# A change to a kernel

A Trainium2 kernel in raw Bass. Each change is traced through the code before it is run; then its result is given, and at the end why.

## The inputs

From the reference program:

~~~python
D_MODEL = 1024
BATCH = 1
SEQ = 256
DEPTH = 2
N_MIXERS = 2
N_HEADS = 16
HEAD_DIM = D_MODEL // N_HEADS
MOBA_BLOCK = 256
MOBA_TOPK = 3
Q_CHUNK = 128
POOL_WINDOWS = (2, 4, 8, 16)
N_POOL_GROUPS = len(POOL_WINDOWS)
POOL_GROUP_DIM = D_MODEL // N_POOL_GROUPS
D_FF = ((8 * D_MODEL // 3 + 127) // 128) * 128
N_ATTN_LAYERS = (DEPTH + N_MIXERS - 1) // N_MIXERS
N_POOL_LAYERS = DEPTH // N_MIXERS
EPS = 1e-6
NEG = -1e30
kernel_name = "hybrid_moba_pool_macaron"
_drawn_inputs = setup_inputs
def setup_inputs(seed: int = 0) -> dict:
    key = jax.random.key(seed)
    ks = jax.random.split(key, 11)
    f32 = jnp.float32
    x = jax.random.normal(ks[0], (BATCH, SEQ, D_MODEL), f32)
    ln_gains = 1.0 + 0.02 * jax.random.normal(ks[1], (DEPTH, 3, D_MODEL), f32)
    ffn_w_gate = jax.random.normal(ks[2], (DEPTH, 2, D_MODEL, D_FF), f32) * D_MODEL ** -0.5
    ffn_w_up = jax.random.normal(ks[3], (DEPTH, 2, D_MODEL, D_FF), f32) * D_MODEL ** -0.5
    ffn_w_down = jax.random.normal(ks[4], (DEPTH, 2, D_FF, D_MODEL), f32) * D_FF ** -0.5
    attn_w_qkv = jax.random.normal(ks[5], (N_ATTN_LAYERS, D_MODEL, 3 * D_MODEL), f32) * D_MODEL ** -0.5
    attn_w_o = jax.random.normal(ks[6], (N_ATTN_LAYERS, D_MODEL, D_MODEL), f32) * D_MODEL ** -0.5
    pool_w = jax.random.normal(ks[7], (N_POOL_LAYERS, N_POOL_GROUPS, POOL_GROUP_DIM, POOL_GROUP_DIM), f32) * POOL_GROUP_DIM ** -0.5
    pool_scale = 1.0 + 0.1 * jax.random.normal(ks[8], (N_POOL_LAYERS, D_MODEL), f32)
    final_gain = 1.0 + 0.02 * jax.random.normal(ks[9], (D_MODEL,), f32)
    return {"x": x, "ln_gains": ln_gains, "ffn_w_gate": ffn_w_gate, "ffn_w_up": ffn_w_up,
            "ffn_w_down": ffn_w_down, "attn_w_qkv": attn_w_qkv, "attn_w_o": attn_w_o,
            "pool_w": pool_w, "pool_scale": pool_scale, "final_gain": final_gain}
def setup_inputs(seed=0):
    import zlib
    import numpy as np
    out = dict(_drawn_inputs(seed))
    spreads = {}
    factors = {}
    for name, (base, spread) in spreads.items():
        noise = np.random.default_rng([zlib.crc32(name.encode()), seed]).standard_normal(out[name].shape)
        drawn = base * np.exp(spread * noise) if base else spread * noise
        out[name] = __import__('jax').numpy.asarray(drawn.astype(out[name].dtype))
    for name, factor in factors.items():
        out[name] = (out[name] * factor).astype(out[name].dtype)
    return out
~~~

## The kernel

This version passes the check below. Parts that the changes do not touch are left out, as marked.

~~~python
from contextlib import ExitStack
import concourse.bass as bass
from concourse import mybir
def build_trunk(nc, x_in, ln_gains, w_gate, w_up, w_down, w_qkv, w_o, pool_w, pool_scale, final_gain, out):
    f32 = mybir.dt.float32
    f32r = mybir.dt.float32r
    ALU = mybir.AluOpType
    ACT = mybir.ActivationFunctionType
    AX = mybir.AxisListType
    P = 128
    SEQ, D = x_in.shape[1], x_in.shape[2]
    F = w_gate.shape[3]
    DC = D // P
    FC = F // P
    TT = SEQ // P
    DB = DC // 2
    GW = 256
    GM = GW // P
    GROUPS = F // GW
# ... lines 20 to 23 left out
    WINDOWS = (2, 4, 8, 16)
    NPG = len(WINDOWS)
    EPS = 1e-6
# ... lines 27 to 32 stand in the diff
    assert F % GW == 0 and SEQ == 2 * P and GM * D == ROWS and D % (2 * P) == 0
    GU_TILES = 2 * GROUPS
    DOWN_TILES = DB * len(DOWN_CHUNKS)
    FFN_TILES = GU_TILES + DOWN_TILES
    ATT_TILES = 4 * QUADS
    COUNTS = 3 + 3 * NPG
    CONSTS = COUNTS + 1 + 5 + NPG * 3 * TT
    FFN0, ATT0, FFN1 = 0, FFN_TILES, FFN_TILES + ATT_TILES
    FFN2 = FFN1 + FFN_TILES
    POOL0 = FFN2 + FFN_TILES
    FFN3 = POOL0 + 1
    TILES = FFN3 + FFN_TILES
    FFN_BASE = (FFN0, FFN1, FFN2, FFN3)
    FFN_NORM = (0, 2, 3, 5)
    NEXT_NORM = (1, 3, 4, 6)
# ... lines 48 to 51 left out
    def down_bank(f, d):
        return (gu_half(f, GROUPS) + d) % 8
    def stats_bank(norm):
        return {0: 7, 1: 4, 2: 7, 3: 3, 4: 4, 5: 7, 6: 0}[norm]
    ctx = ExitStack()
    with ctx:
        def sb(name, shape, dt=f32):
            return ctx.enter_context(nc.sbuf_tensor(name, shape, dt))
        def sem(name):
            return ctx.enter_context(nc.semaphore(name))
        raw = sb("raw", [P, RAW, ROWS])
        w_hi = sb("w_hi", [P, SPL, ROWS], f32r)
        w_lo = sb("w_lo", [P, SPL, ROWS], f32r)
        x = sb("x", [P, DC, SEQ])
        xg = sb("xg", [P, DC, 2, SEQ], f32r)
# ... lines 67 to 73 stand in the diff
        sq_sum = sb("sq_sum", [P, SEQ])
        mean = sb("mean", [P, SEQ + TT])
        rms_sq = sb("rms_sq", [P, SEQ + TT])
        rstd = sb("rstd", [P, SEQ + TT])
        rstd_t = rstd[:, 0:SEQ]
        rstd_p = rstd[:, SEQ:SEQ + TT]
        half_rstd = sb("half_rstd", [P, SEQ])
        y_sb = sb("y_sb", [P, 2, SEQ])
        scratch = sb("scratch", [P, 4, GM * SEQ])
        g_sb, s_sb, u_sb, h_sb = [scratch[:, c, :].rearrange("p (m t) -> p m t", m=GM) for c in range(4)]
# ... lines 84 to 91 left out
        sq = soft[:, :, :, :].rearrange("p a b c -> p (a b c)")[:, 0:DC * SEQ].rearrange("p (d t) -> p d t", d=DC)
# ... lines 93 to 98 left out
        x_tok = band[:, :, :, :].rearrange("p (t g) s c -> p t (g s c)", t=TT)
        psum = ctx.enter_context(nc.psum_tensor("psum", [P, 8, 2 * SEQ], f32))
# ... lines 101 to 104 left out
        def main_part(b, count):
            return psum[:, b:b + count, 0:SEQ]
        def corr_part(b, count):
            return psum[:, b:b + count, SEQ:2 * SEQ]
# ... lines 109 to 116 stand in the diff
        half_lo = sem("half_lo")
        warm = sem("warm")
        piece_lo = sem("piece_lo")
        consts_built = sem("consts_built")
        hi_split = sem("hi_split")
        lo_split = sem("lo_split")
        tile_used = sem("tile_used")
        gate_corr = sem("gate_corr")
        gate_sum = sem("gate_sum")
        gate_scaled = sem("gate_scaled")
# ... lines 127 to 132 stand in the diff
        y_done = sem("y_done")
        y_corr = sem("y_corr")
        y_sum = sem("y_sum")
        y_scaled = sem("y_scaled")
        x_T = sem("x_T")
        x_T_last = sem("x_T_last")
# ... lines 139 to 144 stand in the diff
        sq_done = sem("sq_done")
        sq_added = sem("sq_added")
        sq_sum_done = sem("sq_sum_done")
# ... lines 148 to 153 left out
        gains_T = sem("gains_T")
        gains_done = sem("gains_done")
# ... lines 156 to 174 left out
        gate_v = w_gate.rearrange("l s (k p) f -> l s p k f", p=P)
# ... lines 176 to 205 left out
        def wait_pair(eng, norm, c):
# ... lines 207 to 211 left out
            elif norm == 2:
                if c < DB - 1:
                    eng.wait_ge(wo_pair, c + 1)
                else:
                    eng.wait_ge(tile_used, FFN1)
# ... lines 217 to 219 left out
                else:
                    eng.wait_ge(pooled, 1)
        block = ctx.enter_context(nc.Block())
# ... lines 223 to 231 stand in the diff
                dst = raw[:, n % RAW, 0:tile_size(n)]
                sp.dma_start(dst_shape(dst), src).then_inc(raw_loaded[n % RAW], 16)
            def cols(dst):
                return dst.rearrange("p (k f) -> p k f", f=GW)
            def rows(dst):
                return dst.rearrange("p (m d) -> p m d", m=GM)
            def ffn(f, layer, side):
                n0 = FFN_BASE[f]
# ... lines 240 to 259 stand in the diff
                    load(ATT0 + 3 * j + s, cols, qkv_v[0][:, :, s * D + j * GW:s * D + (j + 1) * GW])
            for j in range(QUADS):
                load(ATT0 + 3 * QUADS + j, rows, wo_v[0][:, j])
# ... lines 263 to 267 left out
            for t in range(TT):
                sp.wait_ge(out_scaled_dve, t + 1)
                sp.dma_start(out_v[:, t, D // 2:D], x_tok[:, t, D // 2:D]).then_inc(out_written, 16)
            sp.wait_ge(out_written, 2 * 16 * TT)
        @block.gpsimd
        def _(pool):
# ... lines 274 to 310 left out
        def _(pe):
            def weights(n):
                pe.wait_ge(lo_split, n + 1)
            def mm(out, stationary, moving, start=False, stop=False):
                return nc.tensor.matmul(out, stationary, moving, start=start, stop=stop, skip_group_check=True)
            def passes(out, hi, lo, rhi, rlo, start, stop):
# ... lines 317 to 330 stand in the diff
                    last.then_inc(stats_done, 1)
# ... lines 332 to 339 stand in the diff
            def out_transposes(d):
                pe.wait_ge(xn_done, max(d + 1, 5))
                for t in range(TT):
                    last = nc.tensor.transpose(psum[:, 4 + 2 * t + d // 4, (d % 4) * P:(d % 4 + 1) * P],
                                               xn[:, d, t * P:(t + 1) * P], ident[:, :])
                if d == DC - 1:
                    last.then_inc(out_T, 1)
            def ffn(f):
                n0, norm, g0 = FFN_BASE[f], FFN_NORM[f], f * GROUPS
                def column_chunks(j, side, ks):
                    n = n0 + 2 * j + side
                    b = gu_half(f, j) + GM * side
# ... lines 352 to 371 stand in the diff
                            pe.wait_ge(inv_mean_done, norm + 1)
                        column_chunks(j, side, range(DC))
                def down(pair):
                    for part, chunks in enumerate(DOWN_CHUNKS):
                        n = down_tile(f, pair, part)
                        weights(n)
# ... lines 378 to 394 stand in the diff
                        if f == 3 and pair == DB - 1 and part < len(DOWN_CHUNKS) - 1:
                            for d in ((0, 1, 2, 3), (4, 5))[part]:
                                out_transposes(d)
                                if d % 2:
# ... lines 399 to 409 stand in the diff
                        pe.wait_ge(x_done, DC * norm + 4)
                    column_chunks(0, 0, range(EARLY))
                    column_chunks(0, 1, range(EARLY))
                    column_chunks(0, 0, range(EARLY, DC))
# ... lines 414 to 417 left out
                pe.wait_ge(gate_sum, g0 + GROUPS - 1)
                pe.wait_ge(up_sum, g0 + GROUPS - 1)
                down(0)
                down(1)
                pe.wait_ge(gate_sum, g0 + GROUPS)
# ... lines 423 to 441 stand in the diff
            def column_product(n, b, norm=None, stats_norm=None):
                hi, lo = col_tile(w_hi, n), col_tile(w_lo, n)
                for k in range(DC):
# ... lines 445 to 448 left out
                    for m in range(GM):
                        cols = slice(m * P, (m + 1) * P)
                        last = passes(acc_bank(b)[:, m, :], hi[:, k, cols], lo[:, k, cols], xg_hi[:, k, :],
                                      xg_lo[:, k, :], start=(k == 0 and m == 0), stop=(k == DC - 1))
                last.then_inc(tile_used, 1)
            def row_product(n, src_hi, src_lo, first=False, final=False, halfway=None):
                hi, lo = row_tile(w_hi, n), row_tile(w_lo, n)
                for d in range(DC):
                    if halfway and d == DC // 2:
                        halfway()
                    for m in range(GM):
                        cols = slice(d * P, (d + 1) * P)
                        last = passes(y_acc(d), hi[:, m, cols], lo[:, m, cols], src_hi[:, m, :], src_lo[:, m, :],
# ... lines 462 to 465 left out
            def qkv_tile(j, s, norm=None, stats_norm=None):
# ... lines 467 to 475 left out
                hi, lo = col_tile(w_hi, n), col_tile(w_lo, n)
# ... lines 477 to 493 left out
            def scores(j, half):
# ... lines 495 to 497 left out
                for hh in heads:
                    H = QH * j + hh
# ... lines 500 to 509 left out
            def transposes(j, half):
                for hh in (2 * half, 2 * half + 1):
                    H = QH * j + hh
# ... lines 513 to 518 left out
            def values(j, half):
# ... lines 520 to 525 left out
                for t, toks, cols in ((0, slice(0, SEQ), slice(0, SEQ)), (1, slice(P, SEQ), slice(SEQ, SC))):
                    for hh in heads:
                        last = nc.tensor.matmul(acc_bank(o_bank(j))[head_rows(hh), half, toks],
# ... lines 529 to 557 left out
            pe.wait_ge(x_done, 4 * DC + 4)
            whi = w_hi[:, POOL0 % SPL, :].rearrange("p (g m e) -> p g m e", g=NPG, m=GM)
            wlo = w_lo[:, POOL0 % SPL, :].rearrange("p (g m e) -> p g m e", g=NPG, m=GM)
            for g in range(NPG):
                pe.wait_ge(xg_lo_done, 4 * DC + GM * (g + 1))
                for t in range(TT):
                    toks = slice(t * P, (t + 1) * P)
                    for m in range(GM):
                        k = GM * g + m
                        out = psum[:, g, t * GW:(t + 1) * GW]
# ... lines 568 to 580 stand in the diff
                g, m = d // GM, d % GM
                if m == 0:
                    pe.wait_ge(pool_u_scaled, g + 1)
                reach = P + WINDOWS[g] - 1
                mm(y_acc(d)[:, 0:reach], pool_u[:, g, 0, m * P:(m + 1) * P], band[:, g, 0, 0:reach], start=(d % 2 == 0))
                last = mm(y_acc(d)[:, P:SEQ], pool_u[:, g, 1, m * P:(m + 1) * P], band[:, g, 1, P:SEQ], stop=True)
                if d % 2 and d < DC - 1:
                    last.then_inc(pool_pair, 1)
# ... lines 589 to 596 stand in the diff
                if n >= TILES:
                    return
                act.wait_ge(raw_loaded[n % RAW], 16 * (n // RAW + 1))
                if n >= SPL:
                    act.wait_ge(tile_used, n - SPL + 1)
                size = tile_size(n)
                nc.scalar.activation(w_hi[:, n % SPL, 0:size], raw[:, n % RAW, 0:size], ACT.Copy).then_inc(hi_split, 1)
            def round_chunk(norm, d):
                if norm == 0:
                    wait_pair(act, 0, d // 2)
                    src = y_acc(d)
                else:
                    act.wait_ge(x_done, DC * norm + d + 1)
                    src = x[:, d, :]
                nc.scalar.activation(xg_hi[:, d, :], src, ACT.Copy, scale=gain(norm, d)).then_inc(xg_hi_done, 1)
            def square_x(norm, c):
# ... lines 613 to 619 stand in the diff
                wait_y(act, f, d)
                nc.scalar.activation(y_sb[:, d % 2, :], psum[:, down_bank(f, d), SEQ:2 * SEQ],
                                     ACT.Copy).then_inc(y_corr, 1)
            def gate_up(f):
                n0, g0 = FFN_BASE[f], f * GROUPS
                for j in range(GROUPS):
                    b = gu_half(f, j)
                    act.wait_ge(tile_used, n0 + 2 * j + 1)
                    nc.scalar.activation(g_sb, corr_part(b, GM), ACT.Copy).then_inc(gate_corr, 1)
                    split_hi(n0 + 2 * j + SPL)
                    act.wait_ge(gate_scaled, g0 + j + 1)
                    nc.scalar.activation(s_sb, g_sb, ACT.Silu).then_inc(silu_done, 1)
                    act.wait_ge(tile_used, n0 + 2 * j + 2)
                    nc.scalar.activation(u_sb, corr_part(b + GM, GM), ACT.Copy).then_inc(up_corr, 1)
                    split_hi(n0 + 2 * j + 1 + SPL)
                    act.wait_ge(h_done, g0 + j + 1)
                    nc.scalar.activation(h_all[:, GM * j:GM * (j + 1), 0, :], h_sb, ACT.Copy).then_inc(h_hi_done, 1)
            def finish_chunk(f, d):
# ... lines 638 to 643 stand in the diff
                for pair in range(DB):
                    n = down_tile(f, pair, 0)
                    split_hi(n + SPL)
                    split_hi(n + 1 + SPL)
# ... lines 648 to 660 stand in the diff
                for c in range(DB):
# ... lines 662 to 674 stand in the diff
            act.wait_ge(gains_done, 1)
            for c in range(DB):
                round_chunk(0, 2 * c)
                round_chunk(0, 2 * c + 1)
                act.wait_ge(piece_loaded[c] if c < DB - 1 else raw_loaded[0], 16)
# ... lines 680 to 698 stand in the diff
                nc.scalar.activation(prob[:, b, 0:P], score[:, b, 0:P], ACT.Exp, bias=neg_max[:, b, 0:1],
                                     accum_out=row_sum[:, b, 0:1])
                nc.scalar.activation(prob[:, b, P:SC], score[:, b, P:SC], ACT.Exp, bias=neg_max[:, b, 1:2],
                                     accum_out=row_sum[:, b, 1:2]).then_inc(exp_done, 1)
            def copy_probT(j, hh):
                H = QH * j + hh
                act.wait_ge(probT_done, H + 1)
                nc.scalar.activation(probT[:, H % 2, :], bank(head_bank(j, hh))[:, 0:SC],
                                     ACT.Copy).then_inc(probT_copied, 1)
            split_hi(ATT0 + SPL)
            split_hi(ATT0 + 1 + SPL)
            for j in range(QUADS):
# ... lines 711 to 719 left out
                nc.scalar.activation(o_hi[:, GM * j:GM * (j + 1), :], acc_bank(o_bank(j)),
                                     ACT.Copy).then_inc(o_hi_done, 1)
# ... lines 722 to 726 left out
            down(1)
            root(3)
            gate_up(2)
# ... lines 730 to 743 stand in the diff
            down(3)
            root(6, rstd_p)
            act.wait_ge(out_T, 1)
# ... lines 747 to 751 left out
            for t in range(TT):
                act.wait_ge(out_scaled_act, t + 1)
                act.dma_start(out_v[:, t, 0:D // 2], x_tok[:, t, 0:D // 2]).then_inc(out_written, 16)
        @block.vector
        def _(dve):
            def split_lo(n):
                if n >= TILES:
                    return
                dve.wait_ge(hi_split, n + 1)
                size = tile_size(n)
                nc.vector.tensor_tensor(w_lo[:, n % SPL, 0:size], raw[:, n % RAW, 0:size],
                                        w_hi[:, n % SPL, 0:size].bitcast(f32), ALU.subtract).then_inc(lo_split, 1)
            def rest_chunk(norm, d):
                dve.wait_ge(xg_hi_done, norm * DC + (d + 1 if norm else d // 2 * 2 + 2))
                if norm == 0:
                    wait_pair(dve, 0, d // 2)
                    src = y_acc(d)
                else:
                    dve.wait_ge(x_done, norm * DC + d + 1)
                    src = x[:, d, :]
# ... lines 772 to 774 left out
            def add_squares(norm, c):
                dve.wait_ge(sq_done, norm * DB + c + 1)
                if c > 1:
                    dve.wait_ge(sq_added, FOLDS.index(norm) * (DB - 1) + c - 1)
                nc.vector.tensor_tensor(sq[:, 0:2, :], sq[:, 0:2, :], sq[:, 2 * c:2 * c + 2, :],
                                        ALU.add).then_inc(sq_added, 1)
            def fold_squares(norm):
                dve.wait_ge(sq_added, (FOLDS.index(norm) + 1) * (DB - 1))
                nc.vector.tensor_tensor(sq_sum[:, :], sq[:, 0, :], sq[:, 1, :], ALU.add).then_inc(sq_sum_done, 1)
            steps = [0]
            def newton_step(ins):
# ... lines 786 to 797 stand in the diff
                newton_step(nc.vector.scalar_tensor_tensor(out=rr, in0=rr, scalar=-0.5, in1=m,
                                                           op0=ALU.mult, op1=ALU.mult))
                nc.vector.scalar_tensor_tensor(out=r, in0=rr, scalar=1.5, in1=r,
                                               op0=ALU.add, op1=ALU.mult).then_inc(rstd_done, 1)
                dve.wait_ge(rstd_done, norm + 1)
            rstd_m = rstd_t.unsqueeze(1).broadcast_to([P, GM, SEQ])
            def gate_up(f):
                n0, g0 = FFN_BASE[f], f * GROUPS
                nc.vector.tensor_scalar(half_rstd[:, :], rstd_t, 0.5, None, ALU.mult).then_inc(half_rstd_done, 1)
                for j in range(GROUPS):
                    b = gu_half(f, j)
                    dve.wait_ge(gate_corr, g0 + j + 1)
                    nc.vector.tensor_tensor(g_sb, main_part(b, GM), g_sb, ALU.add).then_inc(gate_sum, 1)
                    dve.wait_ge(gate_sum, g0 + j + 1)
                    nc.vector.tensor_tensor(g_sb, g_sb, rstd_m, ALU.mult).then_inc(gate_scaled, 1)
                    split_lo(n0 + 2 * j + SPL)
# ... lines 814 to 819 stand in the diff
                    dve.wait_ge(h_hi_done, g0 + j + 1)
                    nc.vector.tensor_tensor(h_all[:, GM * j:GM * (j + 1), 1, :], h_sb,
                                            h_all[:, GM * j:GM * (j + 1), 0, :].bitcast(f32),
                                            ALU.subtract).then_inc(h_lo_done, 1)
# ... lines 824 to 838 stand in the diff
                norm = NEXT_NORM[f]
                dve.wait_ge(half_rstd_done, f + 1)
                for pair in range(DB):
# ... lines 842 to 859 left out
            def mixer_boundary(norm, scalar, per_chunk=False):
                for c in range(DB + 1):
                    if c < DB:
                        wait_pair(dve, norm, c)
                        pair = acc_bank(4 + c)
                        xs = x[:, 2 * c:2 * c + 2, :]
                        if per_chunk:
                            for e in range(2):
                                ins = nc.vector.scalar_tensor_tensor(out=xs[:, e, :], in0=pair[:, e, :],
                                                                     scalar=scalar(2 * c + e), in1=xs[:, e, :],
                                                                     op0=ALU.mult, op1=ALU.add)
                        else:
                            ins = nc.vector.scalar_tensor_tensor(out=xs, in0=pair, scalar=scalar, in1=xs,
                                                                 op0=ALU.mult, op1=ALU.add)
                        ins.then_inc(x_done, 2)
                    if c:
                        rest_chunk(norm, 2 * c - 2)
                        rest_chunk(norm, 2 * c - 1)
                for c in range(1, DB):
# ... lines 879 to 885 stand in the diff
                rest_chunk(0, 2 * c + 1)
                piece = slice(2 * c * GW, (2 * c + 2) * GW)
                if c < DB - 1:
                    dve.wait_ge(piece_hi, c + 1)
                else:
# ... lines 891 to 910 stand in the diff
            dve.wait_ge(consts_built, COUNTS)
# ... lines 912 to 919 stand in the diff
                    ins = nc.vector.scalar_tensor_tensor(out=q_sb[:, j % 2], in0=acc_bank(0), scalar=HD ** -0.5,
                                                         in1=rstd_m, op0=ALU.mult, op1=ALU.mult)
                elif s == 1:
# ... lines 923 to 928 left out
            def bias_and_max(j, hh):
                H = QH * j + hh
# ... lines 931 to 953 left out
            for j in range(QUADS):
# ... lines 955 to 969 left out
                nc.vector.tensor_tensor(o_lo[:, GM * j:GM * (j + 1), :], acc_bank(o_bank(j)),
                                        o_hi[:, GM * j:GM * (j + 1), :].bitcast(f32),
                                        ALU.subtract).then_inc(o_lo_done, 1)
# ... lines 973 to 979 left out
            inverse_mean(3)
            refine_rstd(3)
            gate_up(2)
# ... lines 983 to 988 stand in the diff
            split_lo(POOL0 + SPL)
            refine_rstd(5)
# ... lines 991 to 996 left out
            for t in range(TT):
                nc.vector.tensor_scalar(x_tok[:, t, 512:1024], bank(5 + 2 * t), rstd_p[:, t:t + 1], None,
                                        ALU.mult).then_inc(out_scaled_dve, 1)
_INS = ["x", "ln_gains", "ffn_w_gate", "ffn_w_up", "ffn_w_down", "attn_w_qkv", "attn_w_o", "pool_w", "pool_scale",
        "final_gain"]
def kernel(**inputs):
# ... lines 1003 to 1011 left out
    shape = inputs["x"].shape
# ... lines 1013 to 1016 left out
~~~

## The check

Each version is built for the chip and then run in the instruction-level simulator with its race detector on. The run must end, and the outputs must be finite and agree with the reference within bounds. A version can fail by a data race, a semaphore race, a deadlock, NaN or inf, wrong values, a read of memory that it has not written, or a refusal by the build. The simulator fills memory that was never written with NaN and refuses most reads of bytes that still belong to an earlier tile.

## Change 1, to the kernel above

~~~diff
--- before.py
+++ after.py
@@ -27,6 +27,7 @@
     NEG = -1e30
     ROWS = DC * GW
     RAW = 3
+    HALVED = 2
     SPL = 4
     EARLY = 6
     DOWN_CHUNKS = [min(DC, FC - c) for c in range(0, FC, DC)]
@@ -67,7 +68,9 @@
         xg_hi, xg_lo = xg[:, :, 0, :], xg[:, :, 1, :]
         h_all = sb("h_all", [P, FC, 2, SEQ], f32r)
         o_hi, o_lo = h_all[:, 0:DC, 0, :], h_all[:, 0:DC, 1, :]
-        gains_rows = sb("gains_rows", [64, P])
+        NORM_ROWS = 6 * DC
+        gains_rows = sb("gains_rows", [NORM_ROWS, P])
+        late_rows = sb("late_rows", [2 * DC, P])
         gains = sb("gains", [P, 64])
         ident = sb("ident", [P, P])
         ones = sb("ones", [P, P])
@@ -109,8 +112,11 @@
         def y_acc(d):
             return psum[:, 4 + d // 2, (d % 2) * SEQ:(d % 2 + 1) * SEQ]
         raw_loaded = [sem(f"raw_loaded{r}") for r in range(RAW)]
-        consts_loaded = sem("consts_loaded")
-        x_loaded = [sem(f"x_loaded{c}") for c in range(2)]
+        gains_loaded = sem("gains_loaded")
+        x_loaded = [sem(f"x_loaded{c}") for c in range(DB)]
+        half_loaded = [sem(f"half_loaded{n}") for n in range(1, HALVED + 1)]
+        late_loaded = sem("late_loaded")
+        late_T = sem("late_T")
         piece_loaded = [sem(f"piece_loaded{c}") for c in range(DB - 1)]
         piece_hi = sem("piece_hi")
         half_hi = sem("half_hi")
@@ -127,6 +133,7 @@
         silu_done = sem("silu_done")
         up_corr = sem("up_corr")
         up_sum = sem("up_sum")
+        up_scaled = sem("up_scaled")
         h_done = sem("h_done")
         h_hi_done = sem("h_hi_done")
         h_lo_done = sem("h_lo_done")
@@ -139,6 +146,7 @@
         wo_pair = sem("wo_pair")
         pool_pair = sem("pool_pair")
         pooled = sem("pooled")
+        pool_product = sem("pool_product")
         x_done = sem("x_done")
         xg_hi_done = sem("xg_hi_done")
         xg_lo_done = sem("xg_lo_done")
@@ -223,9 +231,6 @@
         @block.sync
         def _(sp):
             x_v = x_in[0].rearrange("(t p) d -> p t d", p=P)
-            def load_x(c):
-                half = slice(c * D // 2, (c + 1) * D // 2)
-                sp.dma_start(x_tok[:, :, half], x_v[:, :, half]).then_inc(x_loaded[c], 16)
             def load(n, dst_shape, src):
                 if n >= RAW:
                     sp.wait_ge(lo_split, n - RAW + 1)
@@ -240,20 +245,26 @@
                 g, u, dn = gate_v[layer, side], up_v[layer, side], down_v[layer, side]
                 for j in range(GROUPS):
                     group = slice(j * GW, (j + 1) * GW)
-                    if n0 + j == FFN0:
-                        for c in range(DB):
-                            if c % 2 == 0:
-                                load_x(c // 2)
-                            pair = slice(2 * c, 2 * c + 2)
-                            sp.dma_start(cols(raw[:, 0, :])[:, pair, :], g[:, pair, group]) \
-                              .then_inc(piece_loaded[c] if c < DB - 1 else raw_loaded[0], 16)
-                    else:
-                        load(n0 + 2 * j, cols, g[:, :, group])
-                    load(n0 + 2 * j + 1, cols, u[:, :, group])
+                    for n, src in ((n0 + 2 * j, g), (n0 + 2 * j + 1, u)):
+                        if n > HALVED:
+                            load(n, cols, src[:, :, group])
+                        elif n > FFN0:
+                            for half in range(2):
+                                ks = slice(half * DC // 2, (half + 1) * DC // 2)
+                                sp.dma_start(cols(raw[:, n, :])[:, ks, :], src[:, ks, group]) \
+                                  .then_inc(raw_loaded[n] if half else half_loaded[n - 1], 16)
+                    if n == HALVED + 1:
+                        sp.dma_start(late_rows[0:DC, :], pool_scale[0].rearrange("(c p) -> c p", p=P)) \
+                          .then_inc(late_loaded, 16)
+                        sp.dma_start(late_rows[DC:2 * DC, :], final_gain.rearrange("(c p) -> c p", p=P)) \
+                          .then_inc(late_loaded, 16)
                 for pair in range(DB):
                     for part, chunks in enumerate(DOWN_CHUNKS):
                         load(down_tile(f, pair, part), cols,
                              dn[:, DC * part:DC * part + chunks, pair * GW:(pair + 1) * GW])
+            for c in range(DB):
+                pair = slice(c * GW, (c + 1) * GW)
+                sp.dma_start(x_tok[:, :, pair], x_v[:, :, pair]).then_inc(x_loaded[c], 16)
             ffn(0, 0, 0)
             for j in range(QUADS):
                 for s in range(3):
@@ -317,14 +328,19 @@
                 mm(out, hi, rhi, start=start)
                 mm(out, hi, rlo)
                 return mm(out, lo, rhi, stop=stop)
-            def split_product(b, hi, lo, both, start, stop):
-                mm(psum[:, b, :], hi, both.rearrange("p s t -> p (s t)"), start=start)
-                return mm(psum[:, b, SEQ:2 * SEQ], lo, both[:, 0, :], stop=stop)
+            def split_products(terms):
+                for b, hi, lo, both, start, stop in terms:
+                    mm(psum[:, b, :], hi, both.rearrange("p s t -> p (s t)"), start=start)
+                for b, hi, lo, both, start, stop in terms:
+                    last = mm(psum[:, b, SEQ:2 * SEQ], lo, both[:, 0, :], stop=stop)
+                return last
             def token_squares(norm, c):
                 b = stats_bank(norm)
                 pe.wait_ge(sq_done, norm * DB + c + 1)
-                for t in range(TT):
-                    for d in (2 * c, 2 * c + 1):
+                for d in (2 * c, 2 * c + 1):
+                    if norm == 6 and d == DC - 1:
+                        pe.wait_ge(sq_done, norm * DB + DB + 1)
+                    for t in range(TT):
                         last = mm(psum[:, b, SEQ + t:SEQ + t + 1], sq[:, d, t * P:(t + 1) * P], ones[:, 0:1],
                                   start=(d == 0 and t == 0), stop=(d == DC - 1))
                 if c == DB - 1:
@@ -332,8 +348,8 @@
             def statistics(norm):
                 b = stats_bank(norm)
                 pe.wait_ge(sq_sum_done, FOLDS.index(norm) + 1)
-                mm(psum[:, b, 0:SEQ], ones[:, :], sq_sum[:, :], start=True, stop=True)
-                for t in range(TT):
+                last = mm(psum[:, b, 0:SEQ], ones[:, :], sq_sum[:, :], start=True, stop=True)
+                for t in range(TT if norm == 1 else 0):
                     last = mm(psum[:, b, SEQ + t:SEQ + t + 1], sq_sum[:, t * P:(t + 1) * P], ones[:, 0:1],
                               start=True, stop=True)
                 last.then_inc(stats_done, 1)
@@ -352,20 +368,26 @@
                     hi, lo = col_tile(w_hi, n), col_tile(w_lo, n)
                     for k in ks:
                         if j == 0 and side == 0:
+                            if norm == 0 and k % 2 == 0 and 0 < k < DC - 2:
+                                x_transposes(k // 2 + 1)
                             pe.wait_ge(xg_lo_done, norm * DC + k + 1)
                         if n == FFN0:
                             if k < DC - 2:
                                 pe.wait_ge(piece_lo, k // 2 + 1)
                             else:
                                 pe.wait_ge(lo_split, 1)
-                        for m in range(GM):
-                            cols = slice(m * P, (m + 1) * P)
-                            last = split_product(b + m, hi[:, k, cols], lo[:, k, cols], xg[:, k], k == 0, k == DC - 1)
+                        elif n <= HALVED and k == 0:
+                            pe.wait_ge(half_lo, n)
+                        elif n <= HALVED and k == DC // 2:
+                            weights(n)
+                        last = split_products([(b + m, hi[:, k, m * P:(m + 1) * P], lo[:, k, m * P:(m + 1) * P],
+                                                xg[:, k], k == 0, k == DC - 1) for m in range(GM)])
                     if k == DC - 1:
                         last.then_inc(tile_used, 1)
                 def gate_up(j):
                     for side, summed in enumerate((gate_sum, up_sum)):
-                        weights(n0 + 2 * j + side)
+                        if n0 + 2 * j + side > HALVED:
+                            weights(n0 + 2 * j + side)
                         if j >= 2:
                             pe.wait_ge(summed, g0 + j - 1)
                         elif side == 1:
@@ -378,17 +400,18 @@
                         hi, lo = col_tile(w_hi, n), col_tile(w_lo, n)
                         for e in range(2):
                             b = down_bank(f, 2 * pair + e)
-                            for c in range(chunks):
-                                k = DC * part + c
-                                if pair == 0 and e == 0 and k % GM == 0:
-                                    pe.wait_ge(h_lo_done, g0 + k // GM + 1)
-                                cols = slice(e * P, (e + 1) * P)
+                            cols = slice(e * P, (e + 1) * P)
+                            for c0 in range(0, chunks, GM):
+                                ks = [DC * part + c for c in (c0, c0 + 1)]
+                                if pair == 0 and e == 0:
+                                    pe.wait_ge(h_lo_done, g0 + ks[0] // GM + 1)
                                 if f == 3 and pair == DB - 1:
-                                    last = passes(main_part(b, 1), hi[:, c, cols], lo[:, c, cols], h_all[:, k, 0, :],
-                                                  h_all[:, k, 1, :], k == 0, k == FC - 1)
+                                    for k, c in zip(ks, (c0, c0 + 1)):
+                                        last = passes(main_part(b, 1), hi[:, c, cols], lo[:, c, cols],
+                                                      h_all[:, k, 0, :], h_all[:, k, 1, :], k == 0, k == FC - 1)
                                 else:
-                                    last = split_product(b, hi[:, c, cols], lo[:, c, cols], h_all[:, k], k == 0,
-                                                         k == FC - 1)
+                                    last = split_products([(b, hi[:, c, cols], lo[:, c, cols], h_all[:, k], k == 0,
+                                                            k == FC - 1) for k, c in zip(ks, (c0, c0 + 1))])
                             if part == len(DOWN_CHUNKS) - 1 and e == 0:
                                 last.then_inc(y_done, 1)
                         last.then_inc(tile_used, 1)
@@ -399,11 +422,11 @@
                                     token_squares(6, d // 2)
                 if f == 0:
                     column_chunks(0, 0, range(DC))
-                    pe.wait_ge(half_lo, 1)
-                    column_chunks(0, 1, range(DC // 2))
-                    weights(n0 + 1)
-                    column_chunks(0, 1, range(DC // 2, DC))
+                    column_chunks(0, 1, range(DC))
                     statistics(norm)
+                    pe.wait_ge(late_loaded, 32)
+                    nc.tensor.transpose(psum[:, stats_bank(0), SEQ:SEQ + 2 * DC], late_rows[:, :],
+                                        ident[0:2 * DC, 0:2 * DC]).then_inc(late_T, 1)
                 else:
                     weights(n0 + 1)
                     if f == 2:
@@ -423,19 +446,21 @@
                 pe.wait_ge(up_sum, g0 + GROUPS)
                 for pair in range(2, DB):
                     down(pair)
+            def x_transposes(c):
+                pe.wait_ge(x_loaded[c], 16)
+                for d in (2 * c, 2 * c + 1):
+                    for t in range(TT):
+                        last = nc.tensor.transpose(y_acc(d)[:, t * P:(t + 1) * P], x_tok[:, t, d * P:(d + 1) * P],
+                                                   ident[:, :])
+                last.then_inc(x_T if c < DB - 1 else x_T_last, 1)
             pe.wait_ge(consts_built, 2)
-            for d in range(DC):
-                if d == DC // 2:
-                    pe.wait_ge(consts_loaded, 48)
-                    nc.tensor.transpose(psum[:, 0, 0:64], gains_rows[:, :], ident[0:64, 0:64]).then_inc(gains_T, 1)
-                if d % (DC // 2) == 0:
-                    pe.wait_ge(x_loaded[d // (DC // 2)], 16)
-                for t in range(TT):
-                    last = nc.tensor.transpose(y_acc(d)[:, t * P:(t + 1) * P], x_tok[:, t, d * P:(d + 1) * P],
-                                               ident[:, :])
-                if d % 2 and d < DC - 1:
-                    last.then_inc(x_T, 1)
-            last.then_inc(x_T_last, 1)
+            for _ in range(12):
+                nc.tensor.transpose(psum[:, 2, 0:P], ident[:, :], ident[:, :])
+            x_transposes(0)
+            pe.wait_ge(gains_loaded, 16)
+            nc.tensor.transpose(psum[:, 0, 0:NORM_ROWS], gains_rows[:, :],
+                                ident[0:NORM_ROWS, 0:NORM_ROWS]).then_inc(gains_T, 1)
+            x_transposes(1)
             pe.wait_ge(consts_built, 3)
             pe.wait_ge(gains_done, 1)
             ffn(0)
@@ -568,13 +593,10 @@
                         mm(out, xg_hi[:, k, toks], whi[:, g, m, :], start=(m == 0))
                         mm(out, xg_hi[:, k, toks], wlo[:, g, m, :])
                         last = mm(out, xg_lo[:, k, toks], whi[:, g, m, :], stop=(m == GM - 1))
-                if g == NPG - 1:
-                    last.then_inc(tile_used, 1)
+                last.then_inc(pool_product if g < NPG - 1 else tile_used, 1)
                 if g == 1:
-                    for c in range(DB - 1):
+                    for c in range(DB):
                         token_squares(4, c)
-                if g == 2:
-                    token_squares(4, DB - 1)
             pe.wait_ge(inv_mean_done, 5)
             pe.wait_ge(consts_built, CONSTS)
             for d in range(DC):
@@ -589,8 +611,8 @@
             last.then_inc(pooled, 1)
             ffn(3)
             out_transposes(DC - 2)
+            token_squares(6, DB - 1)
             out_transposes(DC - 1)
-            token_squares(6, DB - 1)
         @block.scalar
         def _(act):
             def split_hi(n):
@@ -613,7 +635,7 @@
                 act.wait_ge(x_done, DC * norm + 2 * c + 2)
                 pair = slice(2 * c, 2 * c + 2)
                 nc.scalar.activation(sq[:, pair, :], x[:, pair, :], ACT.Square).then_inc(sq_done, 1)
-            def root(norm, r=rstd):
+            def root(norm, r=rstd_t):
                 act.wait_ge(inv_mean_done, norm + 1)
                 nc.scalar.activation(r[:, :], r[:, :], ACT.Sqrt).then_inc(root_done, 1)
             def y_copy(f, d):
@@ -638,6 +660,7 @@
                 if f < 3:
                     round_chunk(NEXT_NORM[f], d)
                 else:
+                    act.wait_ge(gains_done, 2)
                     act.wait_ge(x_done, DC * NEXT_NORM[f] + d + 1)
                     nc.scalar.activation(xn[:, d, :], x[:, d, :], ACT.Copy, scale=gain(6, d)).then_inc(xn_done, 1)
             def down(f):
@@ -648,13 +671,17 @@
                     for d in (2 * pair, 2 * pair + 1):
                         if f < 3 or pair < DB - 1:
                             y_copy(f, d)
+                        if f == 3 and pair == DB - 1:
+                            act.wait_ge(x_done, DC * 6 + d + 1)
+                            nc.scalar.activation(sq[:, d, :], x[:, d, :], ACT.Square).then_inc(sq_done, 1)
                         if pair == DB - 1:
                             finish_chunk(f, d)
                     if pair < DB - 1:
                         split_hi(n + 2 + SPL)
                         finish_chunk(f, 2 * pair)
                         finish_chunk(f, 2 * pair + 1)
-                    square_x(NEXT_NORM[f], pair)
+                    if f < 3 or pair < DB - 1:
+                        square_x(NEXT_NORM[f], pair)
                     if pair == DB - 1 and f != 2:
                         split_hi(n + 2 + SPL)
             def mixer_boundary(norm, n):
@@ -662,13 +689,11 @@
                     round_chunk(norm, 2 * c)
                     round_chunk(norm, 2 * c + 1)
                     square_x(norm, c)
-            norms = ln_gains.rearrange("l s (c p) -> (l s c) p", p=P)
-            nrows = norms.shape[0]
-            act.dma_start(gains_rows[0:nrows, :], norms).then_inc(consts_loaded, 16)
-            act.dma_start(gains_rows[nrows:nrows + DC, :],
-                          pool_scale[0].rearrange("(c p) -> c p", p=P)).then_inc(consts_loaded, 16)
-            act.dma_start(gains_rows[nrows + DC:nrows + 2 * DC, :],
-                          final_gain.rearrange("(c p) -> c p", p=P)).then_inc(consts_loaded, 16)
+            act.dma_start(gains_rows[:, :], ln_gains.rearrange("l s (c p) -> (l s c) p", p=P)).then_inc(gains_loaded, 16)
+            for c in range(DB):
+                pair = slice(2 * c, 2 * c + 2)
+                act.dma_start(raw[:, 0, :].rearrange("p (k f) -> p k f", f=GW)[:, pair, :],
+                              gate_v[0, 0][:, pair, 0:GW]).then_inc(piece_loaded[c] if c < DB - 1 else raw_loaded[0], 16)
             nc.scalar.memzero(row_sum[:, 0, 0:1]).then_inc(warm, 1)
             act.wait_ge(warm, 1)
             nc.scalar.activation(row_sum[:, 0, 1:2], row_sum[:, 0, 0:1], ACT.Square)
@@ -680,19 +705,23 @@
                 piece = slice(2 * c * GW, (2 * c + 2) * GW)
                 nc.scalar.activation(w_hi[:, 0, piece], raw[:, 0, piece],
                                      ACT.Copy).then_inc(piece_hi if c < DB - 1 else hi_split, 1)
-            act.wait_ge(raw_loaded[1], 16)
-            for half in range(2):
-                nc.scalar.activation(w_hi[:, 1, half * ROWS // 2:(half + 1) * ROWS // 2],
-                                     raw[:, 1, half * ROWS // 2:(half + 1) * ROWS // 2],
-                                     ACT.Copy).then_inc(half_hi if half == 0 else hi_split, 1)
-            for c in range(DB):
-                square_x(0, c)
-            split_hi(2)
+            def split_hi_half(n, half):
+                act.wait_ge(raw_loaded[n] if half else half_loaded[n - 1], 16)
+                part = slice(half * ROWS // 2, (half + 1) * ROWS // 2)
+                nc.scalar.activation(w_hi[:, n, part], raw[:, n, part], ACT.Copy).then_inc(hi_split if half else half_hi, 1)
+            split_hi_half(1, 0)
+            split_hi_half(1, 1)
+            square_x(0, 0)
+            square_x(0, 1)
+            split_hi_half(2, 0)
+            square_x(0, 2)
+            square_x(0, 3)
+            split_hi_half(2, 1)
             split_hi(3)
             root(0)
             gate_up(0)
             down(0)
-            root(1)
+            root(1, rstd)
             def exps(H):
                 b = H % 2
                 act.wait_ge(max_done, H + 1)
@@ -730,14 +759,17 @@
             down(2)
             root(4, rstd_p)
             act.wait_ge(rstd_done, 5)
-            act.wait_ge(tile_used, POOL0 + 1)
             for g in range(NPG):
+                if g < NPG - 1:
+                    act.wait_ge(pool_product, g + 1)
+                else:
+                    act.wait_ge(tile_used, POOL0 + 1)
                 for t in range(TT):
                     last = nc.scalar.activation(pool_u[:, g, t, :], psum[:, g, t * GW:(t + 1) * GW], ACT.Copy,
                                                 scale=rstd_p[:, t:t + 1])
                 last.then_inc(pool_u_scaled, 1)
+            mixer_boundary(5, FFN3)
             split_hi(POOL0 - 1 + SPL)
-            mixer_boundary(5, FFN3)
             split_hi(POOL0 + SPL)
             root(5)
             gate_up(3)
@@ -786,12 +818,12 @@
                 steps[0] += 1
                 ins.then_inc(newton, 1)
                 dve.wait_ge(newton, steps[0])
-            def inverse_mean(norm, cols=slice(0, SEQ + TT)):
+            def inverse_mean(norm, cols=slice(0, SEQ)):
                 dve.wait_ge(stats_done, norm + 1)
                 newton_step(nc.vector.tensor_scalar(mean[:, cols], psum[:, stats_bank(norm), cols], 1.0 / D, EPS,
                                                     ALU.mult, ALU.add))
                 nc.vector.reciprocal(rstd[:, cols], mean[:, cols]).then_inc(inv_mean_done, 1)
-            def refine_rstd(norm, cols=slice(0, SEQ + TT)):
+            def refine_rstd(norm, cols=slice(0, SEQ)):
                 r, m, rr = rstd[:, cols], mean[:, cols], rms_sq[:, cols]
                 dve.wait_ge(root_done, norm + 1)
                 newton_step(nc.vector.tensor_tensor(rr, r, r, ALU.mult))
@@ -814,6 +846,9 @@
                     dve.wait_ge(up_corr, g0 + j + 1)
                     nc.vector.tensor_tensor(u_sb, main_part(b + GM, GM), u_sb, ALU.add).then_inc(up_sum, 1)
                     dve.wait_ge(up_sum, g0 + j + 1)
+                    if f == 3:
+                        nc.vector.tensor_tensor(u_sb, u_sb, rstd_m, ALU.mult).then_inc(up_scaled, 1)
+                        dve.wait_ge(up_scaled, j + 1)
                     dve.wait_ge(silu_done, g0 + j + 1)
                     nc.vector.tensor_tensor(h_sb, s_sb, u_sb, ALU.mult).then_inc(h_done, 1)
                     split_lo(n0 + 2 * j + 1 + SPL)
@@ -824,15 +859,20 @@
             def add_y(f, d):
                 y = y_sb[:, d % 2, :]
                 done = DC * f + d + 1
+                main = psum[:, down_bank(f, d), 0:SEQ]
                 if f == 3 and d >= DC - 2:
                     wait_y(dve, f, d)
-                    nc.vector.tensor_tensor(y, psum[:, down_bank(f, d), 0:SEQ], half_rstd[:, :],
-                                            ALU.mult).then_inc(y_scaled, 1)
-                else:
-                    dve.wait_ge(y_corr, done)
-                    nc.vector.tensor_tensor(y, psum[:, down_bank(f, d), 0:SEQ], y, ALU.add).then_inc(y_sum, 1)
-                    dve.wait_ge(y_sum, done)
-                    nc.vector.tensor_tensor(y, y, half_rstd[:, :], ALU.mult).then_inc(y_scaled, 1)
+                    nc.vector.scalar_tensor_tensor(out=x[:, d, :], in0=main, scalar=0.5, in1=x[:, d, :],
+                                                   op0=ALU.mult, op1=ALU.add).then_inc(x_done, 1)
+                    return
+                dve.wait_ge(y_corr, done)
+                nc.vector.tensor_tensor(y, main, y, ALU.add).then_inc(y_sum, 1)
+                dve.wait_ge(y_sum, done)
+                if f == 3:
+                    nc.vector.scalar_tensor_tensor(out=x[:, d, :], in0=y, scalar=0.5, in1=x[:, d, :],
+                                                   op0=ALU.mult, op1=ALU.add).then_inc(x_done, 1)
+                    return
+                nc.vector.tensor_tensor(y, y, half_rstd[:, :], ALU.mult).then_inc(y_scaled, 1)
                 dve.wait_ge(y_scaled, done)
                 nc.vector.tensor_tensor(x[:, d, :], x[:, d, :], y, ALU.add).then_inc(x_done, 1)
             def down(f):
@@ -879,7 +919,7 @@
                     add_squares(norm, c)
                 fold_squares(norm)
             dve.wait_ge(gains_T, 1)
-            nc.vector.tensor_copy(gains[:, :], psum[:, 0, 0:64]).then_inc(gains_done, 1)
+            nc.vector.tensor_copy(gains[:, 0:NORM_ROWS], psum[:, 0, 0:NORM_ROWS]).then_inc(gains_done, 1)
             dve.wait_ge(gains_done, 1)
             for c in range(DB):
                 rest_chunk(0, 2 * c)
@@ -891,20 +931,26 @@
                     dve.wait_ge(hi_split, 1)
                 nc.vector.tensor_tensor(w_lo[:, 0, piece], raw[:, 0, piece], w_hi[:, 0, piece].bitcast(f32),
                                         ALU.subtract).then_inc(piece_lo if c < DB - 1 else lo_split, 1)
+            def split_lo_half(n, half):
+                if half:
+                    dve.wait_ge(hi_split, n + 1)
+                else:
+                    dve.wait_ge(half_hi, n)
+                part = slice(half * ROWS // 2, (half + 1) * ROWS // 2)
+                nc.vector.tensor_tensor(w_lo[:, n, part], raw[:, n, part], w_hi[:, n, part].bitcast(f32),
+                                        ALU.subtract).then_inc(lo_split if half else half_lo, 1)
             for half in range(2):
-                if half == 0:
-                    dve.wait_ge(half_hi, 1)
-                else:
-                    dve.wait_ge(hi_split, 2)
-                part = slice(half * ROWS // 2, (half + 1) * ROWS // 2)
-                nc.vector.tensor_tensor(w_lo[:, 1, part], raw[:, 1, part], w_hi[:, 1, part].bitcast(f32),
-                                        ALU.subtract).then_inc(half_lo if half == 0 else lo_split, 1)
+                split_lo_half(1, half)
                 for c in (2 * half, 2 * half + 1):
                     nc.vector.tensor_copy(x[:, 2 * c:2 * c + 2, :], acc_bank(4 + c)).then_inc(x_done, 2)
-            for c in range(1, DB):
-                add_squares(0, c)
+            add_squares(0, 1)
+            split_lo_half(2, 0)
+            add_squares(0, 2)
+            add_squares(0, 3)
             fold_squares(0)
-            split_lo(2)
+            split_lo_half(2, 1)
+            dve.wait_ge(late_T, 1)
+            nc.vector.tensor_copy(gains[:, NORM_ROWS:64], psum[:, stats_bank(0), SEQ:SEQ + 2 * DC]).then_inc(gains_done, 1)
             inverse_mean(0)
             split_lo(3)
             refine_rstd(0)
@@ -912,8 +958,8 @@
             nc.vector.reciprocal(count[:, :, :], count[:, :, :]).then_inc(inv_cnt_done, 1)
             gate_up(0)
             down(0)
-            inverse_mean(1)
-            refine_rstd(1)
+            inverse_mean(1, slice(0, SEQ + TT))
+            refine_rstd(1, slice(0, SEQ + TT))
             def qkv_scale(j, s):
                 dve.wait_ge(tile_used, ATT0 + 3 * j + s + 1)
                 if s == 0:
@@ -983,6 +1029,7 @@
             down(2)
             inverse_mean(4, slice(SEQ, SEQ + TT))
             refine_rstd(4, slice(SEQ, SEQ + TT))
+            dve.wait_ge(gains_done, 2)
             mixer_boundary(5, lambda d: gains[:, POOL_SCALE_COL + d:POOL_SCALE_COL + d + 1], per_chunk=True)
             split_lo(POOL0 - 1 + SPL)
             inverse_mean(5)
~~~

### Trace

1. Hunks in order.
   - `HALVED = 2`.
   - `gains_rows` becomes [48, P]; `late_rows` [16, P] is new.
   - Semaphores: `gains_loaded`, four `x_loaded`, two `half_loaded`, `late_loaded`, `late_T`, `up_scaled`, `pool_product`.
   - SP: x in four DMAs, tiles 1 and 2 in halves, late rows after tile 3.
   - PE: `split_products`, `token_squares` order, `statistics` token columns only for norm 1, x transposes 2 and 3 inside the first product, half waits, late transpose into bank 7, twelve warm transposes into bank 2.
   - PE pool part: `pool_product`, all norm 4 squares at g == 1. PE end: norm 6 squares before the last transposes.
   - ACT: `root` default `rstd_t`, per-chunk squares at the end of FFN 3, gains and tile 0 DMAs, half splits, pool scaling by group, one split after the boundary.
   - DVE: default cols 0:SEQ, u scaled by rstd in FFN 3, `add_y` with 0.5, half splits, late gains copy, wait for `gains_done` 2.

2. Tile 0 loads. ACT issues four pieces into `raw[:, 0, :]`; pieces 0 to 2 have their own semaphores, piece 3 increments `raw_loaded[0]` to 16. Could SP's tile 3, also in raw slot 0, overwrite early or confuse the count? `load` waits `lo_split` >= 1, and that increment follows DVE's last piece, itself behind ACT's wait for 16. The second increment to 32 is therefore ordered after. Closed.

3. Tiles 1 and 2. Half 0 increments `half_loaded[0]` or `[1]`, half 1 `raw_loaded[1]` or `[2]`. ACT increments `half_hi` to 1 and 2, `hi_split` to 2 and 3. DVE waits `half_hi` n, then `hi_split` n+1. PE at k=0 waits `half_lo` n, at k=4 `weights(n)`, that is `lo_split` 2 and 3. At n=3, `weights(3)` is still called because 3 > HALVED. Each slot's first half ends at column 1024, which is k=0..3. The counts agree.

4. Startup cycle check. PE runs x_transposes 0 and 1, then `ffn(0)`. At k=2 it issues x_transposes(2) (bank 6), at k=4 x_transposes(3) (bank 7). k=0,1 need `xg_lo_done` 2 and `piece_lo` 1, from pair 0; k=2,3 need pair 1, already transposed; k=4 needs pair 2, transposed at k=2; k=6 needs pair 3, transposed at k=4. `x_T` reaches 3 and `x_T_last` 1, as before. ACT and DVE take pairs in the same order, reading banks other than the one PE writes next. The body of `wait_pair` for norm 0 is left out. Nothing waits in a ring.

5. DVE start: lo half (1,0), x pairs 0 and 1, lo half (1,1), x pairs 2 and 3, add 1, lo half (2,0), add 2, add 3, fold, lo half (2,1), late copy. ACT: hi (1,0), (1,1), squares 0 and 1, hi (2,0), squares 2 and 3, hi (2,1). Add 1 needs `sq_done` 2; lo (2,0) needs `half_hi` 2, after squares 0 and 1; adds 2 and 3 need `sq_done` 3 and 4. ACT's squares wait for `x_done` from DVE's x pairs, which come earlier in DVE's order, so there is no ring. The late copy needs `late_T`, after `statistics(0)`, which needs `sq_sum_done`; `late_loaded` needs only SP's tile 3, hence `lo_split` 1. It terminates.

6. Late transpose. Does it damage the statistics in bank 7? It writes columns 256:272, statistics use 0:256. By the Trainium skill's PSUM page, a starting write clears bits but not data outside its output, and no group is open there. DVE waits `late_T` before reading either. Next, PE's up product for j=1 (bank 7 if that half is 4) waits `inv_mean_done` 1, after the late copy in DVE's stream. `gains[:, 48:64]` receives pool scale then final gain, the same rows order as before; the readers wait `gains_done` 2. `late_rows` is complete at 32, both DMAs. Held.

7. Warm transposes write bank 2, never read; the first real product there starts a new group. `ident` stands behind `consts_built` 2 as before.

8. `split_products`. For columns, mains into b and b+1 with start at k=0, then corrections into columns 256:512. For down, both terms share b: main k=0 with start, main k=1 without, then both corrections. No start falls between a correction and its group. FC = 22, chunks 8, 8, 6, all even, so c0+1 never overruns.

9. Norm columns. In `statistics`, token columns are written for norm 1 only, and norm 1 passes slice(0, SEQ+TT) to both DVE helpers with `root(1, rstd)`. Norms 0, 2, 3, 5 use 0:SEQ in all three. Norm 4 uses its explicit slice and `root(4, rstd_p)`. Norm 6's DVE calls are left out; `root(6, rstd_p)` fits a token slice.

10. FFN 3. u_sb is summed, waited, scaled, waited at `up_scaled` j+1 (only f==3 increments, so 1..11), then multiplied. y then takes 0.5 only, mathematically rstd·0.5 as before. Is y_sb overwritten early now that `y_scaled` is skipped? ACT's `finish_chunk` waits `x_done` 48+d+1 before the next pair's copy; that increment is on the instruction reading y. For f<3 `y_scaled` reaches 24 with no gap. PSUM in0 with SBUF in1 is one PSUM tensor, allowed.

11. Norm 6 squares. Prior `sq_done` is 24; c=0..2 give 27, d=6 gives 28, d=7 gives 29. PE waits 28, then 29 at d=7. ACT issues square 6, xn 6, square 7, xn 7; out_transposes(6) needs xn 7 items only. No deadlock, and `out_T` still follows the last transpose.

12. Pool. `token_squares(4, 3)` at g == 1 needs squares from ACT's `down(2)`, independent of the pool product. ACT scales bank g after `pool_product` g+1 while PE writes later banks. Could `pool_u` overlay `sq`? The declaration is left out, yet ACT first waits `rstd_done` 5, which follows `stats_done` for all norm 4 squares. Product g=3 ends in `tile_used` POOL0+1. Bank 4 statistics are read before `inv_mean_done` 5 admits the pooling matmuls. Safe on the printed lines.

13. The moved split: `split_hi(POOL0+3)` feeds FFN3+2, whereas the boundary needs only pooling; DVE already has that order. No ring. SBUF grows 512 bytes per partition.

14. Forecast: no fault found. The riskiest new access is PE's late write into bank 7, closed by `dve.wait_ge(late_T, 1)` ahead of `inverse_mean(0)`. The remaining doubt lies in left-out aliases and gpsimd waits. A pass is expected.

Verdict before the run: it passes the check (chance of passing: 84 in 100).

### Result

The version passed the check. It also gave the right result on a Trainium2 chip.

## Why change 1 passed

A near version failed with a data race:

~~~text
PsumBankConflict: PSUM bank conflict (core 0): PE WRITE(psum) and the earlier DVE READ(psum) both use PSUM bank 7, partitions 0-31, and nothing orders them: the earlier instruction is DVE instruction #19 and engine PE is only synchronized with DVE instructions through #17.
Prior Instruction I-7439 : DVE TensorCopy out=[dt.float32@x_set+1536:[[2048, 128], [1, 512]]] in=[dt.float32@psum_set+3584:[[4096, 128], [1, 512]]]  update:S[x_done]+=2
[cut]
~~~

From that version to this one:

~~~diff
--- before.py
+++ after.py
@@ -424,8 +424,8 @@
                     column_chunks(0, 0, range(DC))
                     column_chunks(0, 1, range(DC))
+                    statistics(norm)
                     pe.wait_ge(late_loaded, 32)
                     nc.tensor.transpose(psum[:, stats_bank(0), SEQ:SEQ + 2 * DC], late_rows[:, :],
                                         ident[0:2 * DC, 0:2 * DC]).then_inc(late_T, 1)
-                    statistics(norm)
                 else:
                     weights(n0 + 1)
~~~

The new late transpose writes `psum[:, stats_bank(0), SEQ:SEQ + 2 * DC]`, which is bank 7. That bank also held transposed x for chunks 6 and 7, and DVE copies it late through `acc_bank(4 + c)` with c = 3. PE's earlier waits do not cover this copy.

`statistics(norm)` stands first. Its `pe.wait_ge(sq_sum_done, FOLDS.index(norm) + 1)` closes the gap. The copy brings `x_done` to 8, ACT's `square_x(0, 3)` waits for 8 and brings `sq_done` to 4, and `add_squares(0, 3)` waits for that. The fold waits for `sq_added` and increments `sq_sum_done`. Every link is a completion increment with a wait.

The near version put the transpose ahead of `statistics(norm)`; the only wait it added after the tile 1 product was `late_loaded`, which counts DMAs. Its message names a DVE TensorCopy at `x_set+1536` (chunk 6) from `psum_set+3584` (bank 7), with PE ordered only through DVE #17, while the copy is #19. The named PE write is likely the late transpose. Different columns would not help, and here the copy reads the whole bank, the transpose's columns included. The deciding rule is the PSUM page's: two engines must not access one bank and quadrant together. The message applies the same rule. The near version on a chip: not run.

The trace in hindsight. The forecast was right, but the trace gave the wrong protection for the risk it ranked first. Step 6 asked about statistics data and the next product, never about DVE's x copy out of bank 7. Step 14 is false: "closed by `dve.wait_ge(late_T, 1)`". That wait orders the transpose before later DVE reads. The earlier copy is ordered by PE's wait for `sq_sum_done` 1 inside `statistics(0)`. Step 5 listed most of the chain (x pair 3, square 3, add 3, fold) but used it only against deadlock.

The counts in steps 3, 10 and 11 recount correctly. Steps 4, 9, 12 and 13 leaned partly on left-out lines; the pass settles their doubts for the checker, and the chip run gave the right result.

To carry over. When a change adds a TensorE write to a PSUM bank that another engine drained earlier, find the PE wait before that write which follows the last drain; free columns and a later consumer's wait do not order it.
